# A change to a kernel

A Trainium2 kernel in raw Bass. Each change is traced through the code before it is run; then its result is given, and at the end why.

## The inputs

From the reference program:

~~~python
D_MODEL = 2048
BATCH = 1
SEQ = 256
DEPTH = 1
N_MIXERS = 3
GRID_W = 64
BRANCH_W = D_MODEL
NORM_EPS = 1e-6
POOL_WINDOWS = (2, 4, 8, 16)
N_POOL_GROUPS = 4
POOL_GROUP_DIM = BRANCH_W // N_POOL_GROUPS
GLA_HEADS = 4
GLA_KEY_W = D_MODEL // 2
GLA_VAL_W = BRANCH_W
GLA_DK = GLA_KEY_W // GLA_HEADS
GLA_DV = GLA_VAL_W // GLA_HEADS
GLA_LOWRANK = 16
GLA_TAU = 16.0
GLA_CHUNK = 64
ATTN_HEAD_DIM = 128
ATTN_HEADS = BRANCH_W // ATTN_HEAD_DIM
ATTN_KV_HEADS = 4
ATTN_GROUP = ATTN_HEADS // ATTN_KV_HEADS
ATTN_Q_W = ATTN_HEADS * ATTN_HEAD_DIM
ATTN_KV_W = ATTN_KV_HEADS * ATTN_HEAD_DIM
ATTN_BLOCK = 128
ROPE_AXIS_DIM = ATTN_HEAD_DIM // 2
ROPE_THETA = 10000.0
DEPTH_2 = 2
CHUNK = 64
N_MIXERS_2 = 2
EPS = 1e-6
A_HEADS = 16
A_HEAD_DIM = 128
A_INNER = A_HEADS * A_HEAD_DIM
CONV_K = 4
B_HEADS = 16
B_HEAD_DIM = 128
B_INNER = B_HEADS * B_HEAD_DIM
LEFT_CHUNKS = 8
BAND = (LEFT_CHUNKS + 1) * CHUNK
REL_CLIP = 256
_drawn_inputs = setup_inputs
def setup_inputs(seed=0):
    out = dict(first_inputs(seed))
    for name, value in second_inputs(seed + 1).items():
        if name != "x":
            out[name + "_2"] = value
    return out
def setup_inputs(seed=0):
    import zlib
    import numpy as np
    out = dict(_drawn_inputs(seed))
    spreads = {}
    factors = {'b_mod': 3.402,
     'norm_w_2': 3.201,
     'a_out_norm_w_2': 5.351,
     'b_q_norm_w_2': 8.0,
     'b_k_norm_w_2': 8.0}
    for name, (base, spread) in spreads.items():
        noise = np.random.default_rng([zlib.crc32(name.encode()), seed]).standard_normal(out[name].shape)
        drawn = base * np.exp(spread * noise) if base else spread * noise
        out[name] = __import__('jax').numpy.asarray(drawn.astype(out[name].dtype))
    for name, factor in factors.items():
        out[name] = (out[name] * factor).astype(out[name].dtype)
    return out
~~~

## The kernel

This version passes the check below. Parts that the changes do not touch are left out, as marked.

~~~python
from contextlib import ExitStack
import numpy as np
import concourse.bass as bass
from concourse import mybir
F32 = mybir.dt.float32
F32R = mybir.dt.float32r
ACT = mybir.ActivationFunctionType
ALU = mybir.AluOpType
P = 128
D = 2048
T = 256
KT = D // P
GC = 512
# ... lines 14 to 17 left out
HL_SLOTS = 8
# ... lines 19 to 24 left out
PAD = 8
# ... lines 26 to 29 left out
REACH = T // 2 + PAD
PAIRS = BATCH * (T + P)
GATES = 2 * KT
# ... lines 33 to 57 left out
    @property
    def v(self):
        return self.c if self.var is None or self.mul == 0 else self.var * self.mul + self.c
class Own:
    def __init__(self, main):
        self.main, self.count, self.steps, self.loop_of = main, {}, [], None
    def also(self, sem):
        self.count[sem.name] = self.count.get(sem.name, Num(0)) + 1
        return sem
    def up(self, sem):
        self.also(sem)
        self.steps.append((sem, self.count[sem.name]))
        return sem
    def last(self, k=1):
        sem, n = self.steps[-k]
        return sem, n.v
    def reset(self):
        self.steps = [(self.main, self.count[self.main.name])]
    def enter(self, i, per):
        for s, k in per.items():
            self.count[s.name] = Num(self.count.get(s.name, Num(0)).c, i, k)
        self.loop_of = (dict(self.count), per)
        self.reset()
    def leave(self, times):
        was, per = self.loop_of
        rose = {n: self.count[n].c - was.get(n, Num(0)).c for n in self.count}
        told = {s.name: k for s, k in per.items()}
        assert {n: k for n, k in rose.items() if k} == told, (rose, told)
        for n in self.count:
            self.count[n] = Num(was[n].c + was[n].mul * times)
        self.reset()
# ... lines 89 to 97 stand in the diff
def mod_before(i):
    return max(k for k in range(i) if MOD_SLOT[k] == MOD_SLOT[i])
def program(nc, weights, mod_w, x_t, c_d, vecs_d, consts_d, window_d, w_ab_d, bias_d, out_d):
    ctx = ExitStack()
    with ctx:
        top = [nc.sbuf_base + (-nc.sbuf_base) % 64]
        def at(name, shape, dtype, offset=None):
            size = int(np.prod(shape[1:])) * 4
            if offset is None:
                offset = top[0]
                top[0] += size + (-size) % 32
            return nc.alloc_sbuf_tensor_at(name, shape, dtype, offset=offset)
        def sem(name):
            return ctx.enter_context(nc.semaphore(name))
        raw = at("raw", [P, RAW_SLOTS, SLAB_K * GC], F32)
        w_hi_at = top[0]
        w_hi = at("w_hi", [P, HL_SLOTS, SLAB_K * GC], F32R)
        w_lo_at = top[0]
        w_lo = at("w_lo", [P, HL_SLOTS, SLAB_K * GC], F32R)
        a_at = top[0]
        a_hi = at("a_hi", [P, KT, T], F32R)
        a_lo = at("a_lo", [P, KT, T], F32R)
        b_at = top[0]
        b_hi = at("b_hi", [P, KT, T], F32R)
        b_lo = at("b_lo", [P, KT, T], F32R)
        vo_at = top[0]
        vo = at("vo", [P, KT, T], F32)
        x_at = top[0]
        xres = at("xres", [P, KT, T], F32)
        t0_at = top[0]
        t0 = at("t0", [P, 8 * REACH], F32)
        t1 = at("t1", [P, 4 * T], F32)
        t2 = at("t2", [P, 4 * T], F32)
        t34_at = top[0]
        t3 = at("t3", [P, 4 * T], F32)
        t4 = at("t4", [P, 4 * T], F32)
        vecs = at("vecs", [P, V_END], F32)
        consts = at("consts", [P, C_END], F32)
        roots = at("roots", [P, T + 2], F32)
        r1 = roots[:, 0:T]
        r2 = at("r2", [P, T], F32)
        ones_r = at("ones_r", [P, P], F32R)
        gains = at("gains", [P, KT], F32)
        gate_half = at("gate_half", [P, KT], F32)
        modv = at("modv", [P, 3 * KT], F32)
        small = at("small", [P, 4], F32)
        r_tok = at("r_tok", [P, 2], F32)
        decay = at("decay", [P, 2 * HEADS], F32)
        beta = at("beta", [P, 2 * HEADS], F32)
        ab_t = at("ab_t", [P, 5, 2 * HEADS], F32)
        beta_now = at("beta_now", [P, 2, BATCH], F32)
        row_max = at("row_max", [P, 2, BATCH], F32)
        row_sum = at("row_sum", [P, 2, BATCH], F32)
        conv_now = at("conv_now", [P, GM * 4], F32)
        assert top[0] <= nc.sbuf_usable_end, top[0]
        mod_ring = at("mod_ring", [P, MOD_SLOTS, D], F32, b_at)
        mod_late = at("mod_late", [P, 2, D], F32, vo_at)
        u_ring = at("u_ring", [P, U_SLOTS, D // 2], F32, w_lo_at)
# ... lines 156 to 162 stand in the diff
        dec_t = at("dec_t", [P, PAIRS], F32, a_at + 8192)
        gu_t = at("gu_t", [P, PAIRS], F32, a_at + 14336)
        l_t = at("l_t", [P, PAIRS], F32, a_at + 20480)
        a_t = at("a_t", [P, PAIRS], F32, a_at + 26624)
        ab_raw = at("ab_raw", [P, KT * 2 * HEADS], F32, vo_at)
        ab_hi = at("ab_hi", [P, KT * 2 * HEADS], F32R, vo_at + 2048)
        ab_lo = at("ab_lo", [P, KT * 2 * HEADS], F32R, vo_at + 4096)
        ab_c = at("ab_c", [P, T], F32, vo_at + 6144)
        s_v = at("s_v", [P, 4 * T], F32, a_at + 16384)
        blk = at("blk", [P, 32, 32], F32, a_at)
        inv = at("inv", [P, 32, 32], F32, a_at + 4096)
        inv_t = at("inv_t", [P, 32, 32], F32, a_at + 8192)
        prod = at("prod", [P, 256], F32, a_at + 12288)
        l_x = at("l_x", [P, PAIRS], F32, x_at)
        a_x = at("a_x", [P, PAIRS], F32, x_at + 6144)
        xc = at("xc", [P, 2 * BATCH * 32], F32, x_at + 12288)
        yc = at("yc", [P, 2 * BATCH * 32], F32, x_at + 13312)
        p_t = at("p_t", [P, PAIRS], F32, vo_at)
        p_tt = at("p_tt", [P, PAIRS], F32, vo_at + 4 * PAIRS)
        sq_hi = at("sq_hi", [P, 4 * T], F32R, vo_at)
        sq_lo = at("sq_lo", [P, 4 * T], F32R, vo_at + 16 * T)
        v_n = at("v_n", [P, 2, GC], F32, vo_at + 8 * PAIRS)
        acc = ctx.enter_context(nc.psum_tensor("acc", [P, 2, 4 * T], F32))
        misc = ctx.enter_context(nc.psum_tensor("misc", [P, 2048], F32))
        ident = consts[:, C_ID:C_ID + P]
        ones = consts[:, C_ONE:C_ONE + P]
        eps = small[:, 0:1]
        log_q = small[:, 1:2]
        def tiles(t, n=4, w=T):
            return t[:, 0:n * w].rearrange("p (k t) -> p k t", k=n)
        l_d = [nc.dram_tensor(f"l{k}_d", (P, HEADS * w), F32).ap() for k, w in ((0, T), (1, P))]
        a_d = [nc.dram_tensor(f"a{k}_d", (P, HEADS * w), F32).ap() for k, w in ((0, T), (1, P))]
        inv_d = [nc.dram_tensor(f"inv{k}_d", (P, 2, HEADS, 32), F32).ap() for k in (0, 1)]
        bias_x = nc.dram_tensor("bias_x", (P, HEADS * T), F32).ap()
        x_d = nc.dram_tensor("x_d", (P, KT, T), F32).ap()
        s_raw = [sem(f"s_raw{i}") for i in range(RAW_SLOTS)]
        s_hi = sem("s_hi")
        s_lo = sem("s_lo")
        s_gate = sem("s_gate")
        s_used = sem("s_used")
        s_free = sem("s_free")
        s_opnd = sem("s_opnd")
        s_tmp = sem("s_tmp")
        s_rnd = sem("s_rnd")
# ... lines 207 to 213 stand in the diff
        s_u_sum = sem("s_u_sum")
        s_utok = sem("s_utok")
        s_window = sem("s_window")
        s_pool = sem("s_pool")
        s_pool_hi = sem("s_pool_hi")
        s_pooled = sem("s_pooled")
        s_silu_g = sem("s_silu_g")
        s_vec = sem("s_vec")
        s_con = sem("s_con")
        s_x = [sem(f"s_xq{i}") for i in range(4)]
        s_silu_c = sem("s_silu_c")
        s_sq = sem("s_sq")
        s_sums = sem("s_sums")
        s_stat = sem("s_stat")
        s_root = sem("s_root")
        s_var2 = sem("s_var2")
        s_x1 = sem("s_x1")
        s_eps = sem("s_eps")
        s_dve = sem("s_dve")
        s_act = sem("s_act")
        s_outs = [sem(f"s_outs{j}") for j in range(4)]
        s_ab = sem("s_ab")
        s_ab_hi = sem("s_ab_hi")
        s_ab_lo = sem("s_ab_lo")
        s_ab_mm = sem("s_ab_mm")
        s_ab_act = sem("s_ab_act")
        s_ab_dve = sem("s_ab_dve")
        s_tap = sem("s_tap")
        s_sq2 = sem("s_sq2")
        s_nrm = sem("s_nrm")
# ... lines 244 to 295 left out
        s_zb = sem("s_zb")
        s_y = sem("s_y")
        block = ctx.enter_context(nc.Block())
        @block.sync
        def _(sp):
            sp.dma_start(c_all[:], c_d.to_broadcast([P, D])).then_inc(s_c, 16)
            sp.dma_start(vecs[:], vecs_d).then_inc(s_vec, 16)
            def mod_block(i):
                if 4 <= i < 28 or i >= 30:
                    sp.wait_ge(s_mod_used, mod_before(i) + 1)
                elif i >= 28:
                    sp.wait_ge(s_pool, 2 if i == 28 else 4)
                slot = MOD_SLOT[i]
                to = mod_ring[:, slot] if slot < MOD_SLOTS else mod_late[:, slot - MOD_SLOTS]
                sp.dma_start(to, mod_w[i]).then_inc(s_mod[slot], 16)
            def u_piece(kt, half):
                slot = 2 * (kt % 4) + half
                if kt >= 4:
                    sp.wait_ge(s_u_used[half], kt - 3)
                row = (2 * kt + half) * P
                sp.dma_start(u_ring[:, slot], weights[row:row + P, :]).then_inc(s_u[slot], 16)
            def land(q, slot):
                sp.dma_start(raw[:, slot], weights[bass.ds((q + U_PIECES).times(P).v, P), :]
                             ).then_inc(s_raw[slot], 16)
            def piece(q):
                if q >= RAW_SLOTS:
                    sp.wait_ge(s_lo, q - RAW_SLOTS + 1)
                land(Num(q), q % RAW_SLOTS)
            for kt in range(KT):
                mod_block(scale_at(kt))
                if kt < 4:
# ... lines 327 to 337 stand in the diff
            for kt in range(8, 12):
                mod_block(shift_at(kt))
                piece(kt - 4)
            for kt in range(12, KT):
                mod_block(shift_at(kt))
                piece(kt - 4)
            for q in range(12, 56):
                piece(q)
            def slabs_between(a, b):
                with sp.Fori(a // 4, b // 4) as i:
                    for k in range(4):
                        sp.wait_ge(s_lo, Num(k - 3, i, 4).v)
                        land(Num(k, i, 4), k)
            middle = slab_of(Num(G_A + 9)).c + AHEAD + SLABS + 1
            slabs_between(56, middle)
            sp.wait_ge(s_inv, 1)
            for k, tile in enumerate((inv, inv_t)):
                for half in range(2):
                    for b in range(4):
                        at_ = (half * 4 + b) * HEADS
                        dst = inv_d[k][32 * b:32 * b + 32, half].rearrange("s h t -> h s t")
                        sp.dma_start(dst, tile[at_:at_ + HEADS]).then_inc(s_invd, 16)
                    m = middle + 2 * k + half
                    sp.wait_ge(s_lo, m - RAW_SLOTS + 1)
                    land(Num(m), m % RAW_SLOTS)
            slabs_between(middle + 4, N_SLABS)
            for j in range(4):
                sp.wait_ge(s_y, j + 1)
                sp.dma_start(out_d[:, 4 * j:4 * j + 4], vo[:, 4 * j:4 * j + 4]).then_inc(s_outs[j], 16)
            for j in range(4):
# ... lines 368 to 387 stand in the diff
            up_tile = up[:, 0:P].unsqueeze(1).to_broadcast([P, BATCH, P])
            pool.wait_ge(s_ab_dve, 6)
            for i in range(4):
                if i:
                    pool.wait_ge(s_dm, i)
                for h in range(BATCH):
                    for b, w, at_ in ((0, T, h * T), (1, P, BATCH * T + h * P)):
                        col = b * HEADS + BATCH * i + h
                        last = pool.tensor_scalar(gu_t[:, at_:at_ + w], up[:, 0:w], decay[:, col:col + 1], None,
                                                  ALU.mult)
                        last.then_inc(s_gu, 1)
                if i == 0:
                    pool.wait_ge(s_opnd, O_A)
                    pool.wait_ge(s_sq, 4 + 20)
                    pool.dma_start(x_d, xres[:]).then_inc(s_xd, 16)
                if i:
                    for k in range(2):
                        pool.wait_ge(s_ld[k], 16 * i)
                        pool.wait_ge(s_ad[k], 16 * i)
                pool.wait_ge(s_e, i + 1)
                for view in (dec_t[:, 0:BATCH * T].rearrange("p (h t) -> p h t", h=BATCH)[:, :, 0:P],
                             dec_t[:, BATCH * T:PAIRS].rearrange("p (h t) -> p h t", h=BATCH)):
                    pool.tensor_tensor(view, view, up_tile, ALU.mult).then_inc(s_em, 1)
                for tile, done, dst, sems in ((l_t, s_l, l_d, s_ld), (a_t, s_a, a_d, s_ad)):
                    pool.wait_ge(done, i + 1)
                    pool.dma_start(dst[0][:, BATCH * T * i:BATCH * T * (i + 1)], tile[:, 0:BATCH * T]
                                   ).then_inc(sems[0], 16)
                    pool.dma_start(dst[1][:, BATCH * P * i:BATCH * P * (i + 1)], tile[:, BATCH * T:PAIRS]
                                   ).then_inc(sems[1], 16)
            for k in range(2):
                pool.wait_ge(s_ld[k], 64)
# ... lines 419 to 427 left out
            block_mask = consts[:, C_BD:C_BD + P].rearrange("p (b t) -> p b t", b=4)
# ... lines 429 to 439 left out
            def off_diagonal(col):
                mask = consts[:, col:col + P].unsqueeze(1).to_broadcast([P, BATCH, P])
# ... lines 442 to 480 left out
            pool.dma_start(xres[:], x_d).then_inc(s_xb, 16)
# ... lines 482 to 489 left out
        def _(pe):
# ... lines 491 to 507 left out
            def group(free, n0, par, slot0, hi, lo, kt0=0, slabs=SLABS, ready=None,
# ... lines 509 to 511 left out
                for s in range(slabs):
                    slot = (slot0 + s) % HL_SLOTS
                    pe.wait_ge(s_lo, (n0 + (s + 1)).v)
                    for kk in range(SLAB_K):
# ... lines 516 to 518 left out
                        row = slice(kk * GC, (kk + 1) * GC)
                        last = products(acc[:, par], kt, kt == slabs * SLAB_K - 1, w_hi[:, slot, row],
                                        w_lo[:, slot, row], hi[:, kt0 + kt], lo[:, kt0 + kt])
# ... lines 522 to 542 left out
            def u_first(kt):
                pe.wait_ge(s_hu, kt + 1)
# ... lines 545 to 547 left out
            def row_sums():
                pe.wait_ge(s_sums, 1)
# ... lines 550 to 555 left out
            def pool_windows(j):
# ... lines 557 to 560 left out
                for m in range(GM):
                    ch = slice(m * P, (m + 1) * P)
                    nc.tensor.matmul(out[:, m * T:m * T + REACH], u_tok[:, j, 0, ch], window[:, j, 0],
                                     start=m % 2 == 0, stop=False, skip_group_check=True)
                    last = nc.tensor.matmul(out[:, (m + 1) * T - REACH:(m + 1) * T], u_tok[:, j, 1, ch],
                                            window[:, j, 1], start=False, stop=m % 2 == 1, skip_group_check=True)
                last.then_inc(s_pool, 1)
            pe.wait_ge(s_con, 16)
# ... lines 569 to 585 left out
            pe.wait_ge(s_hu, KT)
            for j in range(4):
# ... lines 588 to 595 left out
                last.then_inc(s_u_sum, 1)
            for j in range(1, 4):
                pool_windows(j)
            def g_half(part, j):
                if part == 0:
                    pe.wait_ge(s_pooled, j + 1)
                for s in range(HALF_SLABS):
                    n = (part * 4 + j) * HALF_SLABS + s
                    slot = n % HL_SLOTS
                    pe.wait_ge(s_lo, n + 1)
                    for kk in range(SLAB_K):
# ... lines 607 to 609 left out
                        row = slice(kk * GC, (kk + 1) * GC)
                        last = by_channel(pair_of_banks(j), kt, kt == KT - 1, w_hi[:, slot, row], w_lo[:, slot, row],
# ... lines 612 to 621 left out
            def early_sums():
                pe.wait_ge(s_sums, 4)
                partition_sums(t3, misc[:, 0:T], last=False)
                pe.wait_ge(s_sums, 5)
# ... lines 626 to 660 left out
            def log_decays(i):
                pe.wait_ge(s_rinv, Num(1, i, 2).v)
                pe.wait_ge(s_gu, Num(8, i, 8).v)
                later = consts[:, C_GT:C_GT + P]
# ... lines 665 to 719 left out
            def solve(j, step):
# ... lines 721 to 726 left out
                elif step == 1:
# ... lines 728 to 731 left out
                elif step == 2:
# ... lines 733 to 739 left out
                elif step == 3:
                    pe.wait_ge(s_solve_act, 6 * j + 3)
                    done = eight(1, t3, t0)
                elif step == 4:
# ... lines 744 to 747 left out
                elif step == 5:
# ... lines 749 to 753 left out
                elif step == 6:
# ... lines 755 to 775 left out
            def early_sums_b():
                pe.wait_ge(s_sums, 7)
                partition_sums(t3, misc[:, 0:T], last=False)
            for j in range(4):
                g = Num(G_AOUT + j)
                group(g + (-1), slab_of(g), j % 2, 0, a_hi, a_lo, ready=lambda kt: O_A + kt // 4 + 1,
                      fillers={0: {0: lambda: head_sums(Num(12), t4, 1024)}, 3: {6: early_sums_b}}.get(j))
# ... lines 783 to 847 left out
        def _(act):
            own = Own(s_hi)
            def hi_parts(n, count):
                for k in range(count):
# ... lines 852 to 861 left out
            def round_tiles(out, src, ready, bias=None):
                act.wait_ge(s_tmp, ready)
# ... lines 864 to 874 left out
            def modulated(kt):
                act.wait_ge(s_mod_used, scale_at(kt) + 1)
                if kt % 4 == 0:
                    act.wait_ge(s_x[kt // 4], 16)
                nc.scalar.activation(vo[:, kt], xres[:, kt], ACT.Copy, scale=modv[:, KT + kt:KT + kt + 1]
                                     ).then_inc(own.up(s_hu), 1)
            def squares(j):
# ... lines 882 to 884 left out
                nc.scalar.activation((t0, t1, t2, t1)[j][:, 0:4 * T], wide(xres, 4 * j), ACT.Square
                                     ).then_inc(own.up(s_sq), 1)
            def operand_a(kt):
                round_tiles(a_hi[:, kt], tiles(t2)[:, kt % 4], kt + 1, bias=modv[:, kt:kt + 1])
            def u_by_token(j):
                act.wait_ge(s_u_sum, j + 1)
                for half in range(2):
                    src = acc[:, j] if j < 2 else misc[:, (j - 2) * 2 * GC:(j - 1) * 2 * GC]
                    nc.scalar.activation(u_tok[:, j, half], src[:, half * GC:(half + 1) * GC], ACT.Copy,
                                         scale=roots[:, T + half:T + half + 1]
                                         ).then_inc(own.up(s_utok if half else s_act), 1)
            def pooled_hi(j):
                act.wait_ge(s_pool, j + 1)
                if j % 2 == 0:
                    act.wait_ge(s_mod_used, shift_at(8 if j == 0 else 11) + 1)
                src = acc[:, j] if j < 2 else misc[:, (j - 2) * 2 * GC:(j - 1) * 2 * GC]
                nc.scalar.activation(wide(b_hi, 4 * j), src, ACT.Copy).then_inc(own.up(s_pool_hi), 1)
            def gate_g(j):
                act.wait_ge(s_used, 4 * HALF_SLABS + HALF_SLABS * (j + 1))
                src = acc[:, j] if j < 2 else misc[:, (j - 2) * 2 * GC:(j - 1) * 2 * GC]
                nc.scalar.activation(wide(vo, 4 * j), src, ACT.Silu).then_inc(own.up(s_silu_g), 1)
            act.wait_ge(s_c, 16)
            nc.scalar.activation(silu_b[:], c_all[:], ACT.Silu).then_inc(own.up(s_silu_c), 1)
            act.wait_ge(s_eps, 2)
            for kt in range(4):
                modulated(kt)
                squares(kt)
            modulated(4)
            act.wait_ge(s_stat, 1)
            rsqrt(roots[:], misc[:, 2 * GC:2 * GC + T + 2], s_root, scale=1.0 / D)
            modulated(5)
            operand_a(0)
            operand_a(1)
# ... lines 918 to 935 stand in the diff
            operand_a(9)
            u_by_token(0)
            operand_a(10)
            u_by_token(1)
            operand_a(11)
            u_by_token(2)
            hi_parts(Num(4), 1)
            pooled_hi(0)
            u_by_token(3)
            hi_parts(Num(5), 1)
            pooled_hi(1)
            hi_parts(Num(6), 2)
            pooled_hi(2)
            pooled_hi(3)
            for kt in range(12, KT):
                operand_a(kt)
                hi_parts(Num(kt - 4), 1)
            hi_parts(Num(12), 15)
            for j in range(4):
                gate_g(j)
                hi_parts(Num(27 + 4 * j), 4 if j < 3 else 2)
            for j in range(4):
                round_tiles(wide(a_hi, 4 * j), t2[:, 0:4 * T], O_H + 1 + j)
                hi_parts(Num(N_GRP + 9 + 2 * j), 2)
            hi_parts(Num(N_WOUT + 9), 6)
            for j in range(4):
                if j == 2:
                    act.wait_ge(s_ab, 16)
                    nc.scalar.activation(ab_hi[:], ab_raw[:], ACT.Copy).then_inc(own.up(s_ab_hi), 1)
                act.wait_ge(s_x1, j + 1)
                if j == 0:
                    act.wait_ge(s_gains, 1)
                for m in range(GM):
                    round_scaled(b_hi[:, 4 * j + m], xres[:, 4 * j + m], gains[:, 4 * j + m:4 * j + m + 1])
                if j >= 2:
                    act.wait_ge(s_sums, 2 * j - 1)
                plain, weighed = (t3, t4) if j == 0 else (t0, t1)
                nc.scalar.activation(plain[:, 0:4 * T], wide(xres, 4 * j), ACT.Square).then_inc(own.up(s_sq), 1)
                for m in range(GM):
                    nc.scalar.activation(tiles(weighed)[:, m], xres[:, 4 * j + m], ACT.Square,
# ... lines 976 to 978 left out
                if j == 3:
                    hi_parts(n, 3)
                    act.wait_ge(s_stat, 2)
                    rsqrt(r1, misc[:, 0:T], s_root, scale=1.0 / D)
                    act.wait_ge(s_var2, 1)
                    rsqrt(r2[:], r2[:], s_root, scale=1.0 / D)
# ... lines 985 to 1023 left out
            def solve_copies(j, step):
# ... lines 1025 to 1035 left out
                elif step in out:
# ... lines 1037 to 1066 left out
            for j in range(4):
                act.wait_ge(s_x1, 4 + j + 1)
                for m in range(GM):
                    kt = 4 * j + m
                    round_scaled(b_hi[:, kt], xres[:, kt], vecs[:, V_NW1 + kt:V_NW1 + kt + 1])
                if j >= 2:
                    act.wait_ge(s_sums, 4 + j)
                nc.scalar.activation((t3 if j == 0 else t0)[:, 0:4 * T], wide(xres, 4 * j), ACT.Square
                    ).then_inc(own.up(s_sq), 1)
                n = slab_of(Num(G_AOUT + j)) + AHEAD
                if j == 3:
                    hi_parts(n, 3)
                    act.wait_ge(s_stat, 4)
                    rsqrt(r1, misc[:, 0:T], s_root, scale=1.0 / D)
# ... lines 1081 to 1086 left out
            with act.Fori(0, 4) as i:
# ... lines 1088 to 1112 left out
                act.wait_ge(s_max, Num(1, i, 1).v)
                for half, k, w in halves_of_pairs():
                    for h in range(BATCH):
                        at_ = k + h * w
                        last = (half, h) == (0, BATCH - 1)
                        nc.scalar.activation(p_t[:, at_:at_ + w], p_t[:, at_:at_ + w], ACT.Exp,
                                                     bias=row_max[:, half, h:h + 1],
                                                     accum_out=row_sum[:, half, h:h + 1]
                                                         ).then_inc(own.up(s_prob if last else s_act), 1)
                hi_parts(n + 2, 4)
                act.wait_ge(s_pt, Num(1, i, 1).v)
                nc.scalar.activation(p_tt[:, 0:BATCH * T], misc[:, 0:BATCH * T], ACT.Copy
                    ).then_inc(own.up(s_ptc_act), 1)
                hi_parts(n + 6, 2)
                g = g + 1
                act.wait_ge(s_zbr, Num(1, i, 1).v)
                nc.scalar.activation(t1[:, 0:4 * T], t1[:, 0:4 * T], ACT.Silu).then_inc(own.up(s_zb), 1)
                hi_parts(slab_of(g) + AHEAD, 2)
                act.wait_ge(s_tmp, Num(T_B + 1, i, 1).v)
                nc.scalar.activation(a_hi[:, bass.ds(i * 4, 4)].rearrange("p k t -> p (k t)"),
                                             t1[:, 0:4 * T], ACT.Copy).then_inc(own.up(s_rnd), 1)
                hi_parts(slab_of(g) + (AHEAD + 2), 6)
                own.leave(4)
            for j in range(4):
                hi_parts(slab_of(Num(G_BOUT + j)) + AHEAD, SLABS)
        @block.vector
        def _(dve):
            own = Own(s_lo)
            def summed(tile, weight, col, start, out, done):
                nc.vector.tensor_tensor_reduce(out=tile, in0=tile, in1=weight, scale=1.0, scalar=start,
                                               op0=ALU.mult, op1=ALU.add, accum_out=out
# ... lines 1144 to 1155 stand in the diff
                    m = n + k
                    if m.var is None and m.c >= N_SLABS:
                        return
                    q = m
                    slot = m.c % HL_SLOTS
                    if m.var is None and m.c < HL_SLOTS:
                        if m.c < HL_SLOTS - 2:
                            dve.wait_ge(s_u_used[m.c % 2], KT - 3 + m.c // 2)
                        else:
                            dve.wait_ge(s_u_sum, 2 if m.c % 2 == 0 else 4)
                    dve.wait_ge(s_hi, (m + 1).v)
                    nc.vector.tensor_tensor(w_lo[:, slot], raw[:, q.c % RAW_SLOTS],
                                                    w_hi[:, slot].bitcast(F32), ALU.subtract
                                                        ).then_inc(own.up(s_lo), 1)
                    since = m.c - N_GATE
                    if m.var is None and since >= 0 and since % 4 < 3 and since // 4 * 3 + since % 4 < GATES:
                        add_gate(since // 4 * 3 + since % 4)
            def lo_tiles(out_lo, src, hi, rounded, bias=None):
                dve.wait_ge(s_rnd, rounded)
                if bias is None:
                    ins = nc.vector.tensor_tensor(out_lo, src, hi.bitcast(F32), ALU.subtract)
                else:
                    ins = nc.vector.scalar_tensor_tensor(out=out_lo, in0=src, scalar=bias, in1=hi.bitcast(F32),
                                                         op0=ALU.add, op1=ALU.subtract)
                ins.then_inc(own.up(s_opnd), 1)
            def lo_scaled(kt, scales, col, rounded):
                dve.wait_ge(s_rnd, rounded)
                nc.vector.scalar_tensor_tensor(out=b_lo[:, kt], in0=xres[:, kt], scalar=scales[:, col + kt:col + kt + 1],
                                               in1=b_hi[:, kt].bitcast(F32), op0=ALU.mult, op1=ALU.subtract
                                               ).then_inc(own.up(s_opnd), 1)
            def add(out, in0, in1, op=ALU.add, done=None):
                nc.vector.tensor_tensor(out, in0, in1, op).then_inc(own.up(done or s_dve), 1)
            def scaled(out, src, scalar, row, done=None):
                nc.vector.scalar_tensor_tensor(out=out, in0=src, scalar=scalar, in1=row,
                                                       op0=ALU.mult, op1=ALU.mult
                                                           ).then_inc(own.up(done or s_dve), 1)
            def mod_column(i, col):
                slot = MOD_SLOT[i]
                dve.wait_ge(s_mod[slot], 16 * (mod_use(i) + 1))
                tile = mod_ring[:, slot] if slot < MOD_SLOTS else mod_late[:, slot - MOD_SLOTS]
                summed(tile, silu_b[:], col, vecs[:, V_BMOD + col:V_BMOD + col + 1], modv[:, col:col + 1], s_mod_used)
            def scale_column(kt):
                mod_column(scale_at(kt), KT + kt)
            def shift_column(kt):
                mod_column(shift_at(kt), kt)
            def normed(kt):
                if kt == 0:
                    dve.wait_ge(s_root, 1)
                scaled(tiles(t2)[:, kt % 4], xres[:, kt], modv[:, KT + kt:KT + kt + 1], r1, s_tmp)
            def operand_a(kt):
                dve.wait_ge(s_mod_used, shift_at(kt) + 1)
                lo_tiles(a_lo[:, kt], tiles(t2)[:, kt % 4], a_hi[:, kt], kt + 1, bias=modv[:, kt:kt + 1])
            def pooled_lo(j):
                dve.wait_ge(s_pool_hi, j + 1)
                src = acc[:, j] if j < 2 else misc[:, (j - 2) * 2 * GC:(j - 1) * 2 * GC]
                nc.vector.tensor_tensor(wide(b_lo, 4 * j), src, wide(b_hi, 4 * j).bitcast(F32), ALU.subtract
                                        ).then_inc(own.up(s_pooled), 1)
            def add_squares(j):
                dve.wait_ge(s_sq, j + 1)
                if j > 1:
                    dve.wait_ge(*own.last())
                add(t0[:, 0:4 * T], t0[:, 0:4 * T], (t0, t1, t2, t1)[j][:, 0:4 * T], done=s_sums if j == 3 else None)
            dve.wait_ge(s_vec, 16)
            nc.vector.tensor_scalar(vecs[:, V_BMOD + KT:V_BMOD + 2 * KT], vecs[:, V_BMOD + KT:V_BMOD + 2 * KT], 1.0, None,
                                    ALU.add).then_inc(own.up(s_dve), 1)
            dve.wait_ge(s_silu_c, 1)
            dve.wait_ge(*own.last())
            for kt in range(3):
                scale_column(kt)
            add_squares(1)
            scale_column(3)
# ... lines 1227 to 1257 stand in the diff
            lo_parts(Num(2), 2)
            for kt in range(9, 12):
                operand_a(kt - 1)
                shift_column(kt)
                normed(kt)
            pooled_lo(0)
            lo_parts(Num(4), 2)
            operand_a(11)
            lo_parts(Num(6), 2)
            for j in range(1, 4):
                pooled_lo(j)
            for kt in range(12, KT):
                shift_column(kt)
                normed(kt)
                lo_parts(Num(kt - 4), 1)
                operand_a(kt)
            lo_parts(Num(12), N_GRP - 3)
            add(gains[:], vecs[:, V_FG:V_FG + KT], vecs[:, V_NW0:V_NW0 + KT], ALU.mult, done=s_gains)
            for j in range(4):
                z = t2
                dve.wait_ge(*own.last())
                dve.wait_ge(s_silu_g, j + 1)
                dve.wait_ge(s_used, N_GRP + GRP_SLABS * (j + 1))
                for m in range(GM):
                    scaled(tiles(z)[:, m], acc[:, j % 2, m * T:(m + 1) * T],
                           vecs[:, V_PSC + 4 * j + m:V_PSC + 4 * j + m + 1], vo[:, 4 * j + m],
                           done=s_tmp if m == 3 else None)
                lo_tiles(wide(a_lo, 4 * j), z[:, 0:4 * T], wide(a_hi, 4 * j), O_H + 1 + j)
                dve.sem_inc(own.also(s_free), 1)
                lo_parts(Num(N_GRP + 9 + 2 * j), 2)
            lo_parts(Num(N_WOUT + 9), 6)
            for j in range(4):
# ... lines 1290 to 1295 stand in the diff
                        out=xres[:, kt], in0=acc[:, j % 2, m * T:(m + 1) * T],
                        scalar=modv[:, 2 * KT + kt:2 * KT + kt + 1], in1=xres[:, kt],
                        op0=ALU.mult, op1=ALU.add).then_inc(own.up(s_x1 if m == 3 else s_dve), 1)
                dve.sem_inc(own.also(s_free), 1)
                for m in range(GM):
                    lo_scaled(4 * j + m, gains, 0, O_Z + 4 * j + m + 1)
                if j in (1, 2):
                    dve.wait_ge(s_sq, 4 + 5 * j + 1)
                    add(t3[:], t3[:], t0[:, 0:4 * T], done=s_sums)
                    dve.wait_ge(s_sq, 4 + 5 * j + 5)
                    add(t4[:], t4[:], t1[:, 0:4 * T], done=s_sums)
                n = slab_of(Num(G_WOUT + j)) + AHEAD
                if j == 3:
                    lo_parts(n, 3)
                    dve.wait_ge(s_root, 2)
                    dve.wait_ge(s_stat, 3)
                    add(r2[:], misc[:, 512:512 + T], r1, ALU.mult)
                    dve.wait_ge(*own.last())
                    add(r2[:], r2[:], r1, ALU.mult, done=s_var2)
                    dve.wait_ge(s_root, 3)
                    add(r2[:], r2[:], r1, ALU.mult)
                    dve.wait_ge(*own.last())
                if j == 2:
                    dve.wait_ge(s_ab_hi, 1)
                    nc.vector.tensor_tensor(ab_lo[:], ab_raw[:], ab_hi[:].bitcast(F32), ALU.subtract
                                            ).then_inc(own.up(s_ab_lo), 1)
                lo_parts(n + 3 if j == 3 else n, 5 if j == 3 else SLABS)
            dve.wait_ge(s_ab_mm, 1)
            add(ab_c[0:2 * HEADS], misc[0:2 * HEADS, 1536:1536 + T], r2[0:2 * HEADS], ALU.mult, done=s_ab_dve)
            dve.wait_ge(s_ab_mm, 2)
            ab = misc[:, 1536:1600].rearrange("p (a h) -> p a h", a=2)
# ... lines 1327 to 1398 left out
            def invert(s):
                below = 31 - s
                tmp = prod[:, 0:below * (s + 1)].rearrange("p (t c) -> p t c", t=below)
                row = inv[:, s, 0:s + 1].unsqueeze(1).to_broadcast([P, below, s + 1])
                col = blk[:, s, s + 1:32].unsqueeze(2).to_broadcast([P, below, s + 1])
                dve.wait_ge(*own.last())
                add(tmp, col, row, ALU.mult)
# ... lines 1406 to 1421 left out
            for g in range(G_A + 8, G_AOUT):
# ... lines 1423 to 1427 left out
                for k in range(8):
# ... lines 1429 to 1454 left out
                    if j >= 0 and k == (2 if last else 6):
                        dve.wait_ge(s_zs, j + 1)
                        add(o, o, t4[:], ALU.mult, done=s_tmp)
# ... lines 1458 to 1461 left out
            for j in range(4):
                for m in range(GM):
                    kt = 4 * j + m
                    scaled(xres[:, kt], xres[:, kt], vecs[:, V_FG + kt:V_FG + kt + 1], r1, done=s_res)
                dve.wait_ge(*own.last())
                dve.wait_ge(s_used, slab_of(Num(G_AOUT + j + 1)).c)
                add(wide(xres, 4 * j), acc[:, j % 2], wide(xres, 4 * j), done=s_x1)
# ... lines 1469 to 1472 left out
                if j in (1, 2):
                    dve.wait_ge(s_sq, 24 + j + 1)
                    add(t3[:], t3[:], t0[:, 0:4 * T], done=s_sums)
# ... lines 1476 to 1479 left out
            with dve.Fori(0, 4) as i:
                own.enter(i, {s_free: 4, s_qs: 2, s_zbr: 1, s_sql: 2, s_bn: 2, s_biased: 1, s_max: 1, s_pn: 1, s_ptc_dve: 1, s_tmp: 1,
# ... lines 1482 to 1531 left out
                add(t1[:, 0:4 * T], t1[:, 0:4 * T], misc[:, 0:4 * T], ALU.mult, done=s_tmp)
# ... lines 1533 to 1540 left out
            for j in range(4):
                dve.wait_ge(s_used, slab_of(Num(G_BOUT + j + 1)).c)
                add(wide(vo, 4 * j), acc[:, j % 2], wide(xres, 4 * j), done=s_y)
# ... lines 1544 to 1552 left out
def build_stream(i):
    w_in = i["pool_w_in"][0]
    u = w_in[:, :D].reshape(U_PIECES // 2, P, 2, D // 2).transpose(0, 2, 1, 3).reshape(U_PIECES, P, D // 2)
    g = slabs(w_in, [D + GC * j for j in range(4)]).reshape(4, 2, HALF_SLABS, P, SLAB_K * GC)
    g = g.transpose(1, 0, 2, 3, 4).reshape(-1, P, SLAB_K * GC)
    gate = i["w_mod"][0][:, 2 * D:].T.reshape(KT, P, 2, D // 2).transpose(0, 2, 1, 3).reshape(GATES, P, D // 2)
# ... lines 1559 to 1561 left out
    order_a = [c for j in range(4) for c in (GC * j, D + GC * j)]
    order_a += [2 * D + GC * j for j in range(4)] + [3 * D + GC * j for j in range(4)]
    order_b = [k * D + GC * j for j in range(4) for k in range(4)]
# ... lines 1565 to 1568 left out
def build_mod(i):
    blocks = i["w_mod"][0][:, :2 * D].T.reshape(2, KT, P, D)
    order = sorted([(scale_at(k), 1, k) for k in range(KT)] + [(shift_at(k), 0, k) for k in range(KT)])
    return np.stack([blocks[which, k] for _, which, k in order])
def build_window():
# ... lines 1574 to 1579 left out
    return np.stack([w[:, :P, :REACH], w[:, P:, T - REACH:]], axis=1).transpose(2, 0, 1, 3)
# ... lines 1581 to 1595 left out
def kernel(**inputs):
# ... lines 1597 to 1601 left out
    arrays = {
        "weights": stream,
        "mod_w": build_mod(i),
        "x_t": i["x"][0].T.reshape(KT, P, T).transpose(1, 0, 2),
        "c": i["c"],
        "vecs": build_vecs(i, order_a),
        "consts": build_consts(),
        "window": build_window(),
        "w_ab": i["a_w_in_2"][0][:, 4 * D:].reshape(KT, P, 2 * HEADS).transpose(1, 0, 2),
# ... lines 1611 to 1618 left out
    return r.results[0]["out"].transpose(2, 1, 0).reshape(1, T, D)
~~~

## The check

Each version is built for the chip and then run in the instruction-level simulator with its race detector on. The run must end, and the outputs must be finite and agree with the reference within bounds. A version can fail by a data race, a semaphore race, a deadlock, NaN or inf, wrong values, a read of memory that it has not written, or a refusal by the build. The simulator fills memory that was never written with NaN and refuses most reads of bytes that still belong to an earlier tile.

## Change 1, to the kernel above

~~~diff
--- before.py
+++ after.py
@@ -89,9 +89,10 @@
 def slab_of(g):
     return g.times(SLABS) + (N_WOUT - G_WOUT * SLABS)
 def scale_at(kt):
-    return kt if kt < 5 else kt + 6 + (kt > 8) + (kt > 11)
+    return kt if kt < 5 else kt + 4 + min(4, (kt - 5) // 2)
 def shift_at(kt):
-    return 5 + kt if kt < 6 else {6: 15, 7: 19}.get(kt, 16 + kt)
+    return 5 + kt if kt < 4 else 3 * kt - 1 if kt < 8 else 16 + kt
+GATE_SLOT = [k % 4 for k in range(24)] + [2 + k % 2 for k in range(24, GATES)]
 MOD_SLOT = [i % 4 for i in range(26)] + [3, 1, 4, 5, 4, 5]
 def mod_use(i):
     return MOD_SLOT[:i].count(MOD_SLOT[i])
@@ -156,7 +157,7 @@
         c_all = at("c_all", [P, D], F32, w_hi_at)
         silu_b = at("silu_b", [P, D], F32, t34_at)
         window = at("window", [P, 4, 2, REACH], F32, t0_at)
-        gate_ring = [at("gate0", [P, D // 2], F32, t0_at), at("gate1", [P, D // 2], F32, t0_at + 32 * REACH)]
+        gate_ring = at("gate_ring", [P, 4, D // 2], F32, x_at)
         u_tok = at("u_tok", [P, 4, 2, GC], F32, vo_at)
         q_n = at("q_n", [P, 4 * T], F32, a_at)
         k_n = at("k_n", [P, 4 * T], F32, a_at + 4096)
@@ -207,7 +208,8 @@
         s_mod = [sem(f"s_mod{i}") for i in range(MOD_SLOTS + 2)]
         s_mod_used = sem("s_mod_used")
         s_c = sem("s_c")
-        s_gate_in = [sem("s_gate_in0"), sem("s_gate_in1")]
+        s_gate_in = [sem(f"s_gate_in{i}") for i in range(4)]
+        s_x_again = [sem(f"s_x_again{i}") for i in range(4)]
         s_u = [sem(f"s_u{i}") for i in range(U_SLOTS)]
         s_u_used = [sem("s_u_used0"), sem("s_u_used1")]
         s_hu = sem("s_hu")
@@ -327,11 +329,11 @@
                     sp.dma_start(xres[:, 4 * kt:4 * kt + 4], x_t[:, 4 * kt:4 * kt + 4]).then_inc(s_x[kt], 16)
                 u_piece(kt, 0)
                 if kt == 4:
-                    for k in range(6):
+                    for k in range(4):
                         mod_block(shift_at(k))
                 u_piece(kt, 1)
-                if kt in (8, 11):
-                    mod_block(shift_at(6 if kt == 8 else 7))
+                if kt in (6, 8, 10, 12):
+                    mod_block(shift_at(kt // 2 + 1))
                 if kt in (12, 14):
                     piece(kt - 12)
                     piece(kt - 11)
@@ -368,20 +370,31 @@
                 sp.wait_ge(s_outs[j], 16)
         @block.gpsimd
         def _(pool):
-            pool.dma_start(consts[:], consts_d).then_inc(s_con, 16)
             pool.memset(small[:, 0:1], EPS).then_inc(s_eps, 1)
             pool.memset(small[:, 1:2], -0.5 * float(np.log(P))).then_inc(s_eps, 1)
+            pool.wait_ge(s_silu_c, 1)
+            pool.dma_start(consts[:], consts_d).then_inc(s_con, 16)
             pool.wait_ge(s_stat, 1)
             pool.dma_start(window[:], window_d).then_inc(s_window, 16)
+            def x_again(j):
+                pool.dma_start(xres[:, 4 * j:4 * j + 4], x_t[:, 4 * j:4 * j + 4]).then_inc(s_x_again[j], 16)
             for k in range(GATES):
-                if k >= 2:
-                    pool.wait_ge(s_gate, k - 1)
-                elif k == 1:
-                    pool.wait_ge(s_sums, 1)
+                slot = GATE_SLOT[k]
+                if k < 4:
+                    if k == 0:
+                        pool.wait_ge(s_u_sum, 1)
+                    pool.wait_ge(s_hu, 4 * k + 4)
+                    pool.wait_ge(s_tmp, 4 * k + 4)
                 else:
-                    pool.wait_ge(s_pool, 4)
+                    pool.wait_ge(s_gate, max(m for m in range(k) if GATE_SLOT[m] == slot) + 1)
                 row = (U_PIECES + N_SLABS + k) * P
-                pool.dma_start(gate_ring[k % 2][:], weights[row:row + P, :]).then_inc(s_gate_in[k % 2], 16)
+                pool.dma_start(gate_ring[:, slot], weights[row:row + P, :]).then_inc(s_gate_in[slot], 16)
+                if k == 25:
+                    x_again(0)
+                    x_again(1)
+            for j in (2, 3):
+                pool.wait_ge(s_gate, GATES + j - 3)
+                x_again(j)
             pool.wait_ge(s_opnd, O_Z)
             pool.dma_start(ab_raw[:], w_ab_d.rearrange("p k c -> p (k c)")).then_inc(s_ab, 16)
             up = consts[:, C_UP:C_UP + T]
@@ -918,18 +931,11 @@
             modulated(6)
             operand_a(2)
             operand_a(3)
-            modulated(7)
-            operand_a(4)
-            operand_a(5)
-            modulated(8)
-            modulated(9)
-            operand_a(6)
-            for kt in range(10, 13):
-                modulated(kt)
-            operand_a(7)
-            modulated(13)
+            for kt in range(4, 8):
+                operand_a(kt)
+                modulated(2 * kt - 1)
+                modulated(2 * kt)
             hi_parts(Num(0), 2)
-            modulated(14)
             modulated(15)
             hi_parts(Num(2), 2)
             operand_a(8)
@@ -1144,12 +1150,13 @@
                                                ).then_inc(own.up(done), 1)
             def add_gate(k):
                 kt = k // 2
-                dve.wait_ge(s_gate_in[k % 2], 16 * (k // 2 + 1))
+                slot = GATE_SLOT[k]
+                dve.wait_ge(s_gate_in[slot], 16 * (GATE_SLOT[:k].count(slot) + 1))
                 half, whole = gate_half[:, kt:kt + 1], modv[:, 2 * KT + kt:2 * KT + kt + 1]
                 base = vecs[:, V_BMOD + 2 * KT + kt:V_BMOD + 2 * KT + kt + 1]
                 if k % 2:
                     dve.wait_ge(s_gate, k)
-                summed(gate_ring[k % 2][:], silu_b[:, k % 2 * (D // 2):(k % 2 + 1) * (D // 2)], kt,
+                summed(gate_ring[:, slot], silu_b[:, k % 2 * (D // 2):(k % 2 + 1) * (D // 2)], kt,
                        half if k % 2 else base, whole if k % 2 else half, s_gate)
             def lo_parts(n, count):
                 for k in range(count):
@@ -1227,31 +1234,25 @@
             add_squares(2)
             add_squares(3)
             scale_column(4)
-            for kt in range(6):
+            for kt in range(4):
                 shift_column(kt)
             scale_column(5)
             normed(0)
             normed(1)
             scale_column(6)
-            for kt in range(4):
-                operand_a(kt)
-                normed(kt + 2)
-                if kt % 2:
-                    scale_column(7 + kt // 2)
-            operand_a(4)
-            operand_a(5)
-            shift_column(6)
-            normed(6)
-            scale_column(9)
+            operand_a(0)
+            operand_a(1)
+            normed(2)
+            normed(3)
+            for kt in range(4, 8):
+                shift_column(kt)
+                operand_a(kt - 2)
+                normed(kt)
+                scale_column(2 * kt - 1)
+                scale_column(2 * kt)
             operand_a(6)
-            scale_column(10)
-            scale_column(11)
-            shift_column(7)
-            normed(7)
-            scale_column(12)
             operand_a(7)
-            for kt in range(13, KT):
-                scale_column(kt)
+            scale_column(15)
             lo_parts(Num(0), 2)
             shift_column(8)
             normed(8)
@@ -1290,6 +1291,7 @@
                 dve.wait_ge(s_used, slab_of(Num(G_WOUT + j + 1)).c)
                 dve.wait_ge(*own.last())
                 dve.wait_ge(s_gate, 8 * (j + 1))
+                dve.wait_ge(s_x_again[j], 16)
                 for m in range(GM):
                     kt = 4 * j + m
                     nc.vector.scalar_tensor_tensor(
~~~

### Trace

1. Hunks in order.
 - `scale_at`, `shift_at`: new stream positions for the mod blocks. `GATE_SLOT` is new.
 - `gate_ring`: from two tiles over t0/t1 to `[P, 4, D // 2]` at `x_at`.
 - Semaphores: `s_gate_in` becomes 4, and `s_x_again` adds 4.
 - SP: shift blocks move inside the kt loop.
 - Pool: consts wait on `s_silu_c`; new gate waits; x is fetched again.
 - ACT: `modulated` and `operand_a` interleave differently.
 - `add_gate`: slot and count come from `GATE_SLOT`.
 - DVE: new column order.
 - DVE x1 loop: a wait on `s_x_again[j]`.

2. Are the positions a permutation? Scales: 0..4, then kt=5→9, 6→10, 7→12, 8→13, 9→15, 10→16, 11→18, 12→19, 13→21, 14→22, 15→23. Shifts: 0..3→5..8, 4→11, 5→14, 6→17, 7→20, 8..15→24..31. Each of 0..31 appears once. `build_mod` sorts by the same functions, so the data follow.

3. SP issue order: 0..3; at kt=4, 4 then 5..8; kt=5: 9; kt=6: 10 and `shift_at(4)`=11; 7: 12; 8: 13, 14; 9: 15; 10: 16, 17; 11: 18; 12: 19, 20; 13..15: 21, 22, 23. Ascending. DVE consumes scale 0..4, shift 0..3 (5..8), 9, 10, then kt=4: 11, 12, 13; kt=5: 14, 15, 16; kt=6: 17, 18, 19; kt=7: 20, 21, 22; last 23. This is the same order, so `s_mod_used` equals index+1, and `mod_before(i) + 1` frees the right slot (i=11 waits 8, block 7 used). One DMA per slot semaphore is in flight.

4. Can SP, ACT, DVE and PE lock? ACT order is modulated 0..4, rsqrt, 5, a0, a1, 6, a2, a3, then a4, 7, 8, a5, 9, 10, a6, 11, 12, a7, 13, 14. DVE `operand_a(0)` needs ACT a0, which follows modulated(5) (`s_mod_used` 10, scale 5, issued before `normed(0)`). DVE `operand_a(2)` at kt=4 needs a2, behind modulated(6) (11, already done). DVE `operand_a(4)` at kt=6 needs a4, which needs `normed(4)` from kt=4. After the loop, operand_a(7) needs a7 behind modulated(12) (20, kt=6). No cycle appears.
 SP: `u_piece(12)` waits 9, so modulated(8), needing index 13, issued at kt=8. `u_piece(15)` waits 12, so modulated(11), behind a6, which needs shift 6 (17, issued at kt=10) and its own scale 18 (kt=11). Both precede. DVE `lo_parts(Num(0), 2)` waits `s_u_used` 13, so modulated(12), which precedes `hi_parts(Num(0), 2)` on ACT. `lo_parts(2, 2)` waits 14: modulated(13), also earlier. The PE interior of this phase is left out.

5. `normed(7)` follows operand_a(5), with tile 3 done; `normed(8)` follows operand_a(7). Both readers close each time.

6. Same-engine reads of modv: the Trainium skill (VectorE: DVE Perf Modes) warns that a fresh `[P,1]` statistic read as a scalar by the next DVE op is stale without a semaphore. `normed(5)` reads scale 5, count 10, while DVE `operand_a(3)` waits only `shift_at(3) + 1`=9. Is it ordered? That same call waits `s_rnd` 4, from an ACT instruction after modulated(6), which waited 11. Closed. `normed(7)` reads scale 7 (13), while operand_a(5) waits 15. ACT a4's bias is shift 4: DVE `operand_a(2)` and then `normed(4)` follow `shift_column(4)`, and `s_tmp` 5 comes from that later DVE instruction in a strict FIFO queue.

7. Gate ring bytes: 4 slots of 4096 B make 16 KiB, exactly xres; slot s is xres tiles 4s..4s+3. Who still reads x? `modulated`, `squares`, `normed`. Gate k<4 waits `s_hu` 4k+4 and `s_tmp` 4k+4: k=0 covers modulated(3) and normed(3); k=3 needs 16 and 16. `squares(j)` is covered because DVE waited `s_sq` for every j before its first `normed`. No other early reader of xres is printed.

8. Slots: k=0..23 use k%4, then 24→2, 25→3, up to 31→3. k=4 waits `s_gate` 1; k=23 waits 20; k=24 waits 23; k=25 waits 24; k=26 waits 25. After k=25, `x_again(0)` and `(1)` overwrite slots last used by k=20 and 21 (counts 21, 22, both below 24). `x_again(2)` waits 31, so k=30 is done; `x_again(3)` waits 32, so k=31 is done. DVE waits for k=24: 16·(6+1)=112, the seventh load of slot 2; k=31: slot 3 earlier count 6+3=9, so 160. The tenth load is right. The in-place write by `summed` is complete when `s_gate` rises.

9. Does DVE reach `s_x_again[0]` with 24 gates done? `lo_parts` before the x1 loop reaches slab N_WOUT+14. From `hi_parts(27 + 4 * j, ...)` matching `lo_parts(Num(12), N_GRP - 3)`, N_GRP=32; with GRP_SLABS of 2, N_WOUT=40, so slab 54. Gate 23 falls at since=30, hence N_GATE ≤ 24 is needed. N_GATE is left out, but silu_b lies over t3/t4 and ACT writes t3/t4 after `s_x1` 1 in the j=0 pass. The passing kernel therefore has all gates (since 41) done by slab 54, which means N_GATE ≤ 13. Gates 30 and 31 are then done too, so j=2 and j=3 cannot hang.

10. The low end: might gate 3 be awaited before `normed(15)`? Gate 3 comes at slab N_GATE+4. Slab 11 follows `normed(15)` on DVE, so N_GATE ≥ 7 suffices. The value is not printed; an overlap over t3/t4 sized as above suggests about 12. Pool's `s_u_sum` 1 comes from PE after `s_hu` KT, independent of gates.

11. Pool's head: `s_eps` rises before the `s_silu_c` wait, and ACT waits only `s_c` before that Silu, so no cycle. PE waits `s_con` 16 before consts. The window still follows `s_stat` 1 into t0, and no gate lands in t0/t1 any longer, so the removed `s_pool`/`s_sums` waits guarded only bytes now untouched. `ab_raw` comes after all gates, which are finished before ACT reaches j==2.

12. x1: DVE reads xres[4j..] after `s_x_again[j]` 16, the full count, so the restored x has landed. The reload reads the same `x_t` rows as the first load. The later `x_d` store and l_x views come after x1. Six more semaphores; the total is not formable, and 256 exist.

13. Weighing: no fault was found. The riskiest new access is the gate DMA into xres, closed by `pool.wait_ge(s_hu, 4 * k + 4)` and `pool.wait_ge(s_tmp, 4 * k + 4)`; next is the return of x, closed by `dve.wait_ge(s_x_again[j], 16)`. Residual doubt lies in the unprinted N_GATE and PE interleave. The forecast is a pass.

Verdict before the run: it passes the check (chance of passing: 88 in 100).

### Result

The version passed the check. It also gave the right result on a Trainium2 chip.

## Why change 1 passed

A near version failed with a data race:

~~~text
RaceCondition: Single-core race (core 0)
WRITE(mod_ring_80) without proper synchronization with prior op WRITE(mod_ring_80) that updates s_mod0 to 112, but this WRITE only waited on s_mod0 >= 96. Both are SDMA packets (numbered per (queue, engine) ring, over the whole run, in the order their producers registered them): prior is packets on HWDGE queue of SP (qSPDynamicHW) engines 0,1,2,3,4,5,6,7,8,9,10,11,12,13,14,15 (#63 on engine 0); current is packets on HWDGE queue of SP (qSPDynamicHW) engines 0,1,2,3,4,5,6,7,8,9,10,11,12,13,14,15 (#66 on engine 0): same ring (engine 0), but no packet from #63 up to (not including) #66 carries DMB [cut]
[cut]
~~~

From that version to this one:

~~~diff
--- before.py
+++ after.py
@@ -90,5 +90,5 @@
     return g.times(SLABS) + (N_WOUT - G_WOUT * SLABS)
 def scale_at(kt):
-    return kt if kt < 5 else kt + 4 + max(0, (kt - 5) // 2)
+    return kt if kt < 5 else kt + 4 + min(4, (kt - 5) // 2)
 def shift_at(kt):
     return 5 + kt if kt < 4 else 3 * kt - 1 if kt < 8 else 16 + kt
~~~

The tightest place is the stream numbering. The code's rule is that each mod block needs its own position, because SP's only guard on a refill is `sp.wait_ge(s_mod_used, mod_before(i) + 1)`, which depends on the position alone.

With `min(4, (kt - 5) // 2)`, scale 15 sits at 15 + 4 + 4 = 23. Scales take 0 to 4, 9, 10, 12, 13, 15, 16, 18, 19, 21, 22, 23, and shifts take 5 to 8, 11, 14, 17, 20, 24 to 31. Each of 0 to 31 is used once.

The near version's `max(0, (kt - 5) // 2)` gives (15 - 5) // 2 = 5, so scale 15 moves to 24, already held by `shift_at(8)`, and 23 is empty. SP then calls `mod_block(24)` twice. Both DMAs go to slot 0 and both wait for `mod_before(24) + 1` = 21.

Count 21 shows only that block 20 was consumed. That is the sixth load of slot 0, hence the message's `s_mod0 >= 96`. The first DMA at 24 is the seventh and raises `s_mod0` to 112, which the second never waited for. The DMA skill page orders no two DMAs by their queue; the completion semaphore does.

The gate loads into `xres` are kept apart from the early reads by the waits on `s_hu` and `s_tmp`, and `dve.wait_ge(s_x_again[j], 16)` covers the return of x.

The trace in hindsight. The forecast was right. Step 2 decided it: it lists scale 15→23 and finds every position used once, which is what the near version lacks. Step 3 adds the SP order and slot waits. Recounted: gate 23 at since 30, gate 31 at 41, waits 112 and 160 for k=24 and k=31, six more semaphores. Steps 9 and 10 rest on the left-out `N_GATE`; "about 12" is a guess, and the bound of 13 is an inference from when t3/t4 are rewritten. Step 4 leaves out PE's interior, and step 6's bias argument leans on unprinted lines of `round_tiles`. The passing run settles the deadlock doubt for the simulator, and the chip's right result shows the same program ended there.

To carry over. When closed formulas assign stream positions to blocks of a shared ring whose refill wait is computed from the position, tabulate them to the last index and check that no position repeats or is skipped.
